# A change to a kernel

A Trainium2 kernel in raw Bass. Each change is traced through the code before it is run; then its result is given, and at the end why.

## The inputs

From the reference program:

~~~python
D_MODEL = 1024
BATCH = 1
SEQ = 256
DEPTH = 4
HEAD_DIM = 128
N_HEADS = D_MODEL // HEAD_DIM
N_DIFF_HEADS = D_MODEL // (2 * HEAD_DIM)
D_FF = 2816
ROPE_THETA = 500000.0
ROT_DIM = HEAD_DIM // 4
Q_BLOCK = 128
N_MIXERS = 3
EPS = 1e-6
NEG = -1e30
SB_NEG = -1e4
N_SB = (DEPTH + 2) // 3
N_DIFF = (DEPTH + 1) // 3
N_FOX = DEPTH // 3
kernel_name = "hybrid_sb_diff_fox_macaron"
F32 = jnp.float32
_drawn_inputs = setup_inputs
def setup_inputs(seed: int = 0) -> dict:
    key = jax.random.key(seed)
    ks = jax.random.split(key, 13)
    D, F = D_MODEL, D_FF
    x = jax.random.normal(ks[0], (BATCH, SEQ, D), F32)
    norm_g = 1.0 + 0.02 * jax.random.normal(ks[1], (DEPTH, 3, D), F32)
    final_g = 1.0 + 0.02 * jax.random.normal(ks[2], (D,), F32)
    ffn_w_gate = jax.random.normal(ks[3], (DEPTH, 2, D, F), F32) * D ** -0.5
    ffn_w_up = jax.random.normal(ks[4], (DEPTH, 2, D, F), F32) * D ** -0.5
    ffn_w_down = jax.random.normal(ks[5], (DEPTH, 2, F, D), F32) * F ** -0.5
    w_qkv = jax.random.normal(ks[6], (DEPTH, D, 3 * D), F32) * D ** -0.5
    w_o = jax.random.normal(ks[7], (DEPTH, D, D), F32) * D ** -0.5
    diff_lambda = 0.1 * jax.random.normal(ks[8], (N_DIFF, 4, HEAD_DIM), F32)
    diff_subln_g = 1.0 + 0.02 * jax.random.normal(ks[9], (N_DIFF, 2 * HEAD_DIM), F32)
    fox_w_f = jax.random.normal(ks[10], (N_FOX, D, N_HEADS), F32) * 0.5 * D ** -0.5
    fox_b_f = 2.0 + 0.1 * jax.random.normal(ks[11], (N_FOX, N_HEADS), F32)
    return {"x": x, "norm_g": norm_g, "final_g": final_g,
            "ffn_w_gate": ffn_w_gate, "ffn_w_up": ffn_w_up, "ffn_w_down": ffn_w_down,
            "w_qkv": w_qkv, "w_o": w_o,
            "diff_lambda": diff_lambda, "diff_subln_g": diff_subln_g,
            "fox_w_f": fox_w_f, "fox_b_f": fox_b_f}
def setup_inputs(seed=0):
    import zlib
    import numpy as np
    out = dict(_drawn_inputs(seed))
    spreads = {}
    factors = {'final_g': 7.805, 'diff_subln_g': 14.876, 'fox_b_f': 31.064, 'fox_w_f': 8.0}
    for name, (base, spread) in spreads.items():
        noise = np.random.default_rng([zlib.crc32(name.encode()), seed]).standard_normal(out[name].shape)
        drawn = base * np.exp(spread * noise) if base else spread * noise
        out[name] = __import__('jax').numpy.asarray(drawn.astype(out[name].dtype))
    for name, factor in factors.items():
        out[name] = (out[name] * factor).astype(out[name].dtype)
    return out
~~~

## The kernel

This version passes the check below. Parts that the changes do not touch are left out, as marked.

~~~python
import math
from contextlib import ExitStack
import numpy as np
import concourse.bass as bass
from concourse import mybir
F32 = mybir.dt.float32
F32R = mybir.dt.float32r
ALU = mybir.AluOpType
ACT = mybir.ActivationFunctionType
AX_X = mybir.AxisListType.X
P = 128
D, T, FF, DEPTH = 1024, 256, 2816, 4
HD = 128
DT = D // P
TB = T // P
COLS = 256
# ... lines 17 to 23 stand in the diff
ATT_CHUNKS = 4 * PAIRS
CHUNKS = DEPTH * (2 * FFN_CHUNKS + ATT_CHUNKS)
NORMS = 3 * DEPTH + 1
# ... lines 27 to 30 left out
FIRST_KS = DT // 2
EARLY_LOADS = 20
CONSTS = 6
# ... lines 34 to 40 stand in the diff
NEG = -1e30
TRI = T + P
ROWS = slice(0, P), slice(P, TRI)
STICK, DIFF, FOX = range(3)
# ... lines 45 to 49 left out
C_END = 1920
HALVES_SWAPPED = [(i + ROT // 2) % ROT for i in range(ROT)]
# ... lines 52 to 72 stand in the diff
    a = np.arange(P)
    c[:, C_ONES:C_ONES + P] = 1.0
# ... lines 75 to 80 left out
    for at, mask in ((C_STRICT_T, strict), (C_CAUSAL, causal)):
# ... lines 82 to 86 left out
    for at, f, sign in ((C_COS, np.cos, 1.0), (C_SIN, np.sin, -1.0)):
        c[0:half, at:at + T] = sign * f(ang)
        c[half:ROT, at:at + T] = f(ang)
    return c
def phases():
    out, chunk, ffn = [], 0, 0
    for layer in range(DEPTH):
        for part in range(3):
            att = part == 1
            out.append((layer, 3 * layer + part, chunk, att, layer if att else ffn))
# ... lines 97 to 130 stand in the diff
    with ExitStack() as ctx:
        def sb(name, shape, dt=F32):
            return ctx.enter_context(nc.sbuf_tensor(name, shape, dt))
        def sem(name):
            return ctx.enter_context(nc.semaphore(name))
# ... lines 136 to 144 left out
        w_lo = sb("w_lo", [P, RING, CHUNK], F32R)
        x = sb("x", [P, TB, D])
        xg = sb("xg", [P, 2, DT, T], F32R)
        m_hi = sb("m_hi", [P, 4, T], F32R)
        m_lo = sb("m_lo", [P, 4, T], F32R)
        with ExitStack() as form_ctx:
            scratch_r = form_ctx.enter_context(nc.sbuf_tensor("scratch_r", [P, 4, 2 * TRI], F32R))
            wide_r = form_ctx.enter_context(nc.sbuf_tensor("wide_r", [P, DT * TRI], F32R))
# ... lines 153 to 158 stand in the diff
        cst = sb("cst", [P, C_END])
        gain = sb("gain", [P, NORMS, DT])
        r_row = sb("r_row", [P, T])
        sums = sb("sums", [P, 2, TB])
        final_gain = sb("final_gain", [P, D])
        mean = sb("mean", [P, TB])
        r_col = sb("r_col", [P, TB])
        half_neg = sb("half_neg", [P, TB])
# ... lines 167 to 175 left out
        lam_e = sb("lam_e", [P, 2])
        lam = sb("lam", [P, 2])
        subln = sb("subln", [P, 2])
        subln_s = sb("subln_s", [P, 2])
        wf = sb("wf", [P, DT, 8])
        wf_parts = sb("wf_parts", [P, DT, 16], F32R)
        bf = sb("bf", [P, 8])
        fg = sb("fg", [P, 4, TB, 8])
# ... lines 184 to 190 stand in the diff
        hi_ready = sem("hi_ready")
        lo_ready = sem("lo_ready")
        top_used = sem("top_used")
# ... lines 194 to 196 left out
        xg_hi_ready, xg_ready = sem("xg_hi_ready"), sem("xg_ready")
        squares_ready = sem("squares_ready")
# ... lines 199 to 205 stand in the diff
        pair_silu_ready, pair_h_ready = sem("pair_silu_ready"), sem("pair_h_ready")
        silu_ready, h_ready, h_psum = sem("silu_ready"), sem("h_ready"), sem("h_psum")
        h_hi_ready, h_split = sem("h_hi_ready"), sem("h_split")
        down_used = sem("down_used")
# ... lines 210 to 248 left out
        attn = work[:, 2:4, 0:TRI]
        last_gained = wide_flat[:, 0:HALF_D]
# ... lines 251 to 257 stand in the diff
        cum_rows = scratch_flat[0:8, 8 * T:9 * T]
        cum_dram = nc.dram_tensor("cum_rows", (8, T), F32, kind="Internal").ap()
# ... lines 260 to 265 stand in the diff
            return wide_flat[:, i * HALF_D:(i + 1) * HALF_D]
        S1, S2, S3, S4 = 1, 0, 4, 2
        def token_hi(i):
            if i in (S1, S2):
                at = 0 if i == S1 else 2
                return scratch_r[:, at:at + 2, 2 * T:2 * TRI]
            at = 5 if i == S3 else 3
            return wide_r[:, at * HALF_D:(at + 1) * HALF_D]
        def token_part(i, k):
            at = 0 if i == S1 else 2 if i == S2 else 5 if i == S3 else 3
# ... lines 276 to 282 left out
        def down(w, c):
# ... lines 284 to 290 left out
        def xg_part(part, bank):
            return part[:, bank // TB * FIRST_KS:(bank // TB + 1) * FIRST_KS, bank % TB * P:(bank % TB + 1) * P]
        def banks_of(n):
            return (0, 2, 1, 3) if n == NORMS - 1 else (0, 1, 2, 3)
# ... lines 295 to 301 stand in the diff
            return w[:, c % RING, :].rearrange("p (k n) -> p k n", k=FIRST_KS)
        def slot_free(eng, c):
# ... lines 304 to 306 left out
            layer, n, c0, att, no = [p for p in phases() if p[2] <= c][-1]
            what, j = (ATT_ORDER if att else FFN_ORDER)[c - c0]
            if (what, j) in (("down", UNITS - 1), ("o", PAIRS - 1)):
                eng.wait_ge(acc_ready, BANKS * (n + 1))
            elif what == "top":
                eng.wait_ge(top_used, no * len(PLAIN) + PLAIN.index(j) + 1)
            elif what == "bottom":
                eng.wait_ge(gu_psum, (no * len(PLAIN) + PLAIN.index(j)) * TB + 2)
# ... lines 315 to 321 stand in the diff
                eng.wait_ge(out_used, layer * (PAIRS - 1) + j + 1)
            else:
                eng.wait_ge(qk_psum, 2 * (layer * PAIRS + j) + (what == "k") + 1)
        block = ctx.enter_context(nc.Block())
        @block.sync
        def _(sp):
            def load(i):
# ... lines 329 to 335 stand in the diff
                if half == 0:
                    sp.dma_start(gain[:], gains).then_inc(gain_loaded, 16)
            for i in range(1, RAW):
                load(i)
            sp.dma_start(cst[:, 0:C_IDENT], consts[:, 0:C_IDENT]).then_inc(ones_loaded, 16)
            for i in range(RAW, EARLY_LOADS):
                load(i)
            for tile, source in ((cst[:, C_LATER:], consts[:, C_LATER:]), (lam_q[:], lam_in), (subln[:], subln_in),
                                 (wf[:], wf_in), (bf[:], bf_in), (final_gain[:], final_in)):
                sp.dma_start(tile, source).then_inc(const_loaded, 16)
            for i in range(EARLY_LOADS, len(LOADS)):
                load(i)
            for i, bank in enumerate(banks_of(NORMS - 1)):
                cols = slice(bank // TB * HALF_D, (bank // TB + 1) * HALF_D)
                if i == BANKS - 1:
                    sp.wait_ge(last_ready, 1)
                    sp.dma_start(out[:, bank % TB, cols], last_gained).then_inc(stored, 16)
                else:
                    sp.wait_ge(y_ready, i + 1)
                    sp.dma_start(out[:, bank % TB, cols], x_part(bank)).then_inc(stored, 16)
            sp.wait_ge(stored, 16 * BANKS)
        @block.gpsimd
        def _(pool):
# ... lines 359 to 361 left out
            for n in range(NORMS - 1):
                pool.wait_ge(mean_ready, n + 1)
                nc.gpsimd.tensor_tensor(r_col[:, 0:1], mean[:, 0:1], half_neg[:, 0:1], ALU.pow)
                nc.gpsimd.tensor_tensor(r_col[:, 1:2], mean[:, 1:2], half_neg[:, 1:2], ALU.pow).then_inc(r_col_ready, 1)
# ... lines 366 to 375 left out
        def _(act):
# ... lines 377 to 381 left out
            def hi(c):
                what, no, j, place, count = USES[c]
# ... lines 384 to 390 stand in the diff
                if half == 0:
                    act.wait_ge(raw_half_loaded, 16)
                    nc.scalar.activation(w_hi[:, 0, 0:HALF], raw[:, 0, 0:HALF], ACT.Copy).then_inc(hi_half_ready, 1)
                else:
                    act.wait_ge(raw_loaded[0], 16)
                    nc.scalar.activation(w_hi[:, 0, HALF:], raw[:, 0, HALF:], ACT.Copy).then_inc(hi_ready, 1)
                    split[0] = 1
            def split_to(c):
                while split[0] <= min(c, CHUNKS - 1):
                    hi(split[0])
                    split[0] += 1
            def ffn(layer, n, c0, _, f):
                split_to(c0 + (4 if n else 3))
                def hidden_hi(s):
                    u = f * UNITS + s
                    act.wait_ge(h_psum, u + 1)
                    nc.scalar.activation(m_hi[:, u % 2 * 2:u % 2 * 2 + 2, :], halves(hidden_bank(s)),
                                         ACT.Copy).then_inc(h_hi_ready, 1)
# ... lines 409 to 413 left out
                def silu(s, tb):
                    act.wait_ge(gu_psum, (f * len(PLAIN) + PLAIN.index(s)) * TB + tb + 1)
                    nc.scalar.activation(hidden_source(s)[tb], unit_bank(s, tb)[:, 0:COLS], ACT.Silu,
                                         scale=r_col[:, tb:tb + 1]).then_inc(silu_ready, 1)
                def plain_step(s):
                    if s == 0:
                        act.wait_ge(r_col_ready, n + 1)
                        silu(0, 0)
                        silu(0, 1)
                        split_to(c0 + 5)
                        token_sums_hi()
# ... lines 425 to 469 stand in the diff
                    elif s in SEVEN:
                        pair_step(s)
                split_to(c0 + FFN_CHUNKS + 3)
            def attention(layer, n, c0, _, kind):
                first = layer * PAIRS
                kind = KINDS[layer]
                def values(j):
# ... lines 477 to 481 left out
                    nc.scalar.activation(v[:, tb, half * HALF_D:(half + 1) * HALF_D], work[:, V_BANK[j], :],
                                         ACT.Identity, scale=r_col[:, tb:tb + 1]).then_inc(v_ready, 1)
# ... lines 484 to 592 left out
            def next_input(n):
# ... lines 594 to 612 left out
                else:
# ... lines 614 to 617 left out
                    nc.scalar.activation(last_gained, last_gained, ACT.Identity,
                                         scale=r_col[:, 1:2]).then_inc(last_ready, 1)
            act.dma_start(cst[:, C_IDENT:C_LATER], consts[:, C_IDENT:C_LATER]).then_inc(ident_loaded, 16)
            for half in range(2):
                part = slice(half * HALF, (half + 1) * HALF)
                act.dma_start(raw[:, 0, part], stream[0, :, part]).then_inc(raw_loaded[0] if half else raw_half_loaded, 16)
# ... lines 624 to 630 left out
        def _(dve):
# ... lines 632 to 637 left out
            def lo(c):
                place = USES[c][3]
                dve.wait_ge(hi_ready, c + 1)
                nc.vector.tensor_tensor(w_lo[:, c % RING, :], raw_at(place), w_hi[:, c % RING, :].bitcast(F32),
                                        ALU.subtract).then_inc(lo_ready, 1)
# ... lines 643 to 666 stand in the diff
                    dve.wait_ge(hi_half_ready, 1)
                    nc.vector.tensor_tensor(w_lo[:, 0, 0:HALF], raw[:, 0, 0:HALF], w_hi[:, 0, 0:HALF].bitcast(F32),
                                            ALU.subtract).then_inc(lo_half_ready, 1)
                else:
                    dve.wait_ge(hi_ready, 1)
                    nc.vector.tensor_tensor(w_lo[:, 0, HALF:], raw[:, 0, HALF:], w_hi[:, 0, HALF:].bitcast(F32),
                                            ALU.subtract).then_inc(lo_ready, 1)
                    split[0] = 1
            def split_to(c):
                while split[0] <= min(c, CHUNKS - 1):
                    lo(split[0])
                    split[0] += 1
            def norm_mean(n):
                dve.wait_ge(squares_ready, BANKS * (n + 1))
                nc.vector.scalar_tensor_tensor(out=mean[:], in0=sums[:, 0, :], scalar=EPS, in1=sums[:, 1, :],
                                               op0=ALU.add, op1=ALU.add).then_inc(mean_ready, 1)
# ... lines 683 to 691 left out
            def ffn(layer, n, c0, _, f):
                def hidden_lo(s):
                    u = f * UNITS + s
                    dve.wait_ge(h_hi_ready, u + 1)
                    nc.vector.tensor_tensor(m_lo[:, u % 2 * 2:u % 2 * 2 + 2, :], halves(hidden_bank(s)),
                                            m_hi[:, u % 2 * 2:u % 2 * 2 + 2, :].bitcast(F32),
                                            ALU.subtract).then_inc(h_split, 1)
# ... lines 699 to 701 left out
                def late_token_sums():
# ... lines 703 to 705 left out
                    nc.vector.tensor_tensor(token_sum(S4), token_sum(2), token_sum(S2), ALU.subtract).then_inc(token_sums_ready, 1)
# ... lines 707 to 713 left out
                def token_sums_lo(parts):
                    for i in parts:
# ... lines 716 to 720 left out
                        nc.vector.tensor_tensor(low, value, high.bitcast(F32), ALU.subtract).then_inc(token_lo_ready, 1)
                def gated(s, tb):
                    dve.wait_ge(silu_ready, (f * len(PLAIN) + PLAIN.index(s)) * TB + tb + 1)
                    nc.vector.scalar_tensor_tensor(out=hidden_source(s)[tb], in0=unit_bank(s, tb)[:, COLS:2 * COLS],
                                                   scalar=r_col[:, tb:tb + 1], in1=hidden_source(s)[tb], op0=ALU.mult,
                                                   op1=ALU.mult).then_inc(h_ready, 1)
                def hidden_of(s, i, place, tb):
                    dve.wait_ge(pair_silu_ready, 4 * (f * len(SEVEN) + SEVEN.index(s)) + i)
                    nc.vector.scalar_tensor_tensor(out=place[:, 0:COLS], in0=place[:, COLS:2 * COLS],
                                                   scalar=r_col[:, tb:tb + 1], in1=place[:, 0:COLS], op0=ALU.mult,
                                                   op1=ALU.mult).then_inc(pair_h_ready, 1)
                def plain_step(s):
                    if s == 0:
                        dve.wait_ge(r_col_ready, n + 1)
                        gated(0, 0)
                        gated(0, 1)
                        if n:
                            early_token_sums()
# ... lines 739 to 797 stand in the diff
                    elif s in SEVEN:
                        pair_step(s)
                split_to(c0 + FFN_CHUNKS + 2)
            def attention(layer, n, c0, _, kind):
# ... lines 802 to 811 left out
                if layer == 0:
                    lp = lam_q[:].rearrange("p (a b) -> p a b", b=2)
                    nc.vector.tensor_tensor(lam_p[:], lp[:, :, 0], lp[:, :, 1], ALU.mult).then_inc(lam_in_ready, 1)
                if layer == 0:
                    dve.wait_ge(wf_hi_ready, 1)
                    nc.vector.tensor_tensor(wf_lo, wf[:], wf_hi.bitcast(F32), ALU.subtract).then_inc(wf_ready, 1)
# ... lines 818 to 1072 left out
            def final_output(tb, half):
                dve.wait_ge(r_col_ready, NORMS + tb)
                part = x_part(TB * half + tb)
# ... lines 1076 to 1087 left out
        def _(pe):
# ... lines 1089 to 1128 left out
            def ffn(layer, n, c0, _, f):
                def gate_up(u, tb, c, ks):
                    tokens = slice(tb * P, (tb + 1) * P)
                    for k in ks:
                        ins = product(unit_bank(u, tb), xg_hi[:, k, tokens], xg_lo[:, k, tokens],
                                      wide_chunk(w_hi, c)[:, k % FIRST_KS, :], wide_chunk(w_lo, c)[:, k % FIRST_KS, :],
                                      start=k == 0, stop=k == DT - 1)
                    return ins
                top, bottom = range(FIRST_KS), range(FIRST_KS, DT)
# ... lines 1138 to 1149 left out
                def very_first_step(u):
# ... lines 1151 to 1171 left out
                    pe.wait_ge(lo_ready, 1)
                    gate_up_rest(u, 0, c0, (2, 3))
                    gate_up_rest(u, 1, c0, (2, 3)).then_inc(top_used, 1)
# ... lines 1175 to 1178 left out
                    pe.wait_ge(lo_ready, 2)
                    for tb in range(TB):
                        pe.wait_ge(xg_ready, 3 + tb)
                        gate_up_rest(u, tb, c0 + 1, bottom).then_inc(gu_psum, 1)
                def first_step(u):
                    turn_part(n, 2)
                    pe.wait_ge(lo_ready, c0 + 1)
# ... lines 1186 to 1189 left out
                    gate_up(u, 1, c0, top).then_inc(top_used, 1)
                def quarter(bank, part, c, first, last):
                    pe.wait_ge(lo_ready, c + 1)
                    for k in range(FIRST_KS):
                        a_hi, a_lo = part(k)
                        ins = product(work[:, bank, :], a_hi, a_lo, wide_chunk(w_hi, c)[:, k, :], wide_chunk(w_lo, c)[:, k, :],
                                      start=first and k == 0, stop=last and k == FIRST_KS - 1, skip=True)
                    ins.then_inc(part_psum, 1)
                def pair_step(s):
                    p, q = f * len(SEVEN) + SEVEN.index(s), c0 + FFN_ORDER.index(("b11", s))
# ... lines 1200 to 1247 stand in the diff
                        gate_up(s, 1, c, top).then_inc(top_used, 1)
                        hidden(s - 1)
                    c = c0 + FFN_ORDER.index(("bottom", s))
                    pe.wait_ge(lo_ready, c + 1)
                    for tb in range(TB):
# ... lines 1253 to 1265 stand in the diff
                    pe.wait_ge(h_ready, (f * len(PLAIN) + PLAIN.index(s)) * TB + 2)
                    for t in range(2):
                        for tb in range(TB):
                            ins = nc.tensor.transpose(hidden_bank(s)[:, t * T + tb * P:t * T + (tb + 1) * P],
                                                      hidden_source(s)[tb][:, t * P:(t + 1) * P], ident)
                    ins.then_inc(h_psum, 1)
                def unit_down(s, banks=(0, 1, 2, 3)):
                    u, c = f * UNITS + s, c0 + FFN_ORDER.index(("down", s))
                    pe.wait_ge(lo_ready, c + 1)
                    pe.wait_ge(h_split, u + 1)
                    return contract_pair(c, u % 2 * 2, s == 0, banks)
                def last_down():
                    u, c = f * UNITS + UNITS - 1, c0 + FFN_CHUNKS - 1
                    pe.wait_ge(lo_ready, c + 1)
                    pe.wait_ge(h_split, u + 1)
# ... lines 1281 to 1287 left out
            def attention(layer, n, c0, _, kind):
# ... lines 1289 to 1317 left out
                def forget_logit(tb, k):
                    tokens = slice(tb * P, (tb + 1) * P)
                    at = tb * 16
# ... lines 1321 to 1352 left out
                def mixed(b):
# ... lines 1354 to 1402 left out
                def apart_squares():
                    pe.wait_ge(osq_ready, PAIRS)
                    for tb in range(TB):
                        for h in range(2):
                            at = h * T + tb * P
# ... lines 1408 to 1481 left out
                before, between = ((0,), (1,)) if kind == STICK else ((0, 1), (2,)) if kind == DIFF else ((0,), (1,))
# ... lines 1483 to 1495 left out
def kernel(x, norm_g, final_g, ffn_w_gate, ffn_w_up, ffn_w_down, w_qkv, w_o,
# ... lines 1497 to 1501 left out
    stream = np.empty((len(LOADS), P, CHUNK), np.float32)
# ... lines 1503 to 1506 left out
    quarter = lambda w, i: wide_rows(w[half(i % 2), half(i // 2)])
    both = lambda a, b, i, u: wide_rows(np.concatenate([w[half(i), u * COLS:(u + 1) * COLS] for w in (a, b)], 1))
    chunks = []
    for what, layer, part, j, _, _ in LOADS:
# ... lines 1511 to 1524 left out
        stream[c] = chunk
# ... lines 1526 to 1544 left out
~~~

## The check

Each version is built for the chip and then run in the instruction-level simulator with its race detector on. The run must end, and the outputs must be finite and agree with the reference within bounds. A version can fail by a data race, a semaphore race, a deadlock, NaN or inf, wrong values, a read of memory that it has not written, or a refusal by the build. The simulator fills memory that was never written with NaN and refuses most reads of bytes that still belong to an earlier tile.

## Change 1, to the kernel above

~~~diff
--- before.py
+++ after.py
@@ -17,7 +17,7 @@
 CHUNK = DT * COLS
 HALF = CHUNK // 2
 UNITS = FF // COLS
-SEVEN = 2, 5, 8
+SEVEN = 3, 5, 7, 9
 PLAIN = [s for s in range(UNITS) if s not in SEVEN and s - 1 not in SEVEN]
 PAIRS = D // COLS
 FFN_CHUNKS = 3 * UNITS + 3 * len(SEVEN)
@@ -34,7 +34,8 @@
 IDLE_TURNS = 20
 IDLE_BETWEEN = 8
 RAW = 4
-DMA_SCRATCH = 8192
+ROLES = {s: ((3, 2, 1, 0), (1, 0, 3, 2))[i % 2] for i, s in enumerate(SEVEN)}
+DMA_SCRATCH = 2048
 RING = 6
 SCALE = HD ** -0.5
 EPS = 1e-6
@@ -52,21 +53,28 @@
 ATT_ORDER = ([("v", 0), ("v", 1), ("q", 0), ("k", 0), ("v", 2), ("v", 3), ("q", 1), ("k", 1)]
              + [x for j in range(2, PAIRS) for x in (("q", j), ("k", j), ("o", j - 2))]
              + [("o", PAIRS - 2), ("o", PAIRS - 1)])
-FORMS = "t1", "t3", "t2", "t4"
+FORMS = "t1", "t2", "t3", "t4"
 PARTS = "b11", "t1", "t2", "b21", "t3", "t4", "b22"
-PAIR_ORDER = *PARTS[:5], "down", *PARTS[5:]
+FIRST_PAIR = "b11", "t1", "t2", "b21", "t3", "down", "t4", "b22"
+NEXT_PAIR = "b11", "t1", "t2", "t3", "b21", "down", "down_next", "t4", "b22"
+LAST_PAIR = "b11", "t1", "t2", "t3", "b21", "down", "t4", "b22"
+def pair_order(s):
+    return FIRST_PAIR if s == SEVEN[0] else LAST_PAIR if s == SEVEN[-1] else NEXT_PAIR
+def part_number(s, what):
+    return [x for x in pair_order(s) if x in PARTS].index(what) + 1
 def ffn_order():
     order = []
-    for s in range(UNITS):
-        if s in SEVEN:
-            order += [(what, s - (what == "down")) for what in PAIR_ORDER]
-        elif s - 1 in SEVEN:
-            continue
-        elif s - 2 in SEVEN:
-            order += [("top", s), ("bottom", s), ("down", s - 2), ("down", s - 1)]
-        else:
-            order += [("top", s), ("bottom", s)] + [("down", s - 1)] * (s > 0)
-    return order + [("down", UNITS - 1)]
+    for s in PLAIN:
+        order += [("top", s), ("bottom", s)] + [("down", s - 1)] * (s > 0)
+    downs = PLAIN[-1]
+    for s in SEVEN:
+        for what in pair_order(s):
+            if what in PARTS:
+                order.append((what, s))
+            else:
+                order.append(("down", downs))
+                downs += 1
+    return order + [("down", s) for s in range(downs, UNITS)]
 FFN_ORDER = ffn_order()
 def constants():
     c = np.zeros((P, C_END), np.float32)
@@ -97,34 +105,33 @@
             chunk += ATT_CHUNKS if att else FFN_CHUNKS
             ffn += not att
     return out
-SUMS, EXTRA = RAW, RAW + 1
+SLOTS = RAW + 2
 def plan():
-    uses, loads, users, places = [], [], [], {}
+    uses, loads = [], []
+    freed, filled = [(-1, None)] * SLOTS, [0] * SLOTS
+    def load(what, layer, n, j, slots, until, release):
+        place = min(slots, key=lambda i: freed[i][0])
+        filled[place] += 1
+        loads.append((what, layer, n % 3, j, place, freed[place][1]))
+        freed[place] = until, release
+        return place, filled[place]
     for layer, n, c0, att, no in phases():
         order = ATT_ORDER if att else FFN_ORDER
+        if not att:
+            freed[RAW:] = [(c0 + 2, ("top", no * len(PLAIN) + 1))] * 2
         for w, (what, j) in enumerate(order, c0):
-            p = no * len(SEVEN) + SEVEN.index(j) if what in PARTS else None
-            if what in ("t1", "t4"):
-                uses.append((what, no, j, SUMS, None))
-            elif what == "t2":
-                uses.append((what, no, j, *places["b11"]))
-            elif what == "b22":
-                uses.append((what, no, j, EXTRA, p + 1))
-            elif what == "t3":
-                uses.append((what, no, j, *places["b12"]))
+            if what == "b11":
+                c = {part: c0 + order.index((part, j)) for part in PARTS}
+                last_form = len(FORMS) * (no * len(SEVEN) + SEVEN.index(j) + 1)
+                homes = {part: load(part, layer, n, j, range(SLOTS), until, release) for part, until, release in (
+                    ("b11", c["t3"], ("lo", c["t3"] + 1)), ("b12", c["b21"] + 1.5, ("form", last_form)),
+                    ("b22", c["b22"], ("lo", c["b22"] + 1)), ("b21", c["t4"], ("lo", c["t4"] + 1)))}
+            if what in PARTS:
+                home = homes[{"t1": "b12", "t2": "b12", "t3": "b11", "t4": "b21"}.get(what, what)]
             else:
-                uses.append((what, no, j, len(users) % RAW, len(users) // RAW + 1))
-            for load in ("b12",) if what == "t1" else () if what in FORMS or what == "b22" else (what,):
-                r = len(users)
-                places[load] = r % RAW, r // RAW + 1
-                loads.append((load, layer, n % 3, j, r % RAW, users[r - RAW] if r >= RAW else None))
-                users.append(("form", len(FORMS) * (p + 1)) if load in ("b11", "b21") else
-                             ("lo", c0 + order.index(("t3", j)) + 1) if load == "b12" else ("lo", w + 1))
-            if what == "t1":
-                earlier = SEVEN.index(j) - 1
-                loads.append(("b22", layer, n % 3, j, EXTRA,
-                              ("top", no * len(PLAIN) + 1) if earlier < 0 else
-                              ("lo", c0 + order.index(("b22", SEVEN[earlier])) + 1)))
+                mixed = not att and ("b11", SEVEN[0]) in order[:w - c0] and j < SEVEN[-1]
+                home = load(what, layer, n, j, range(SLOTS if mixed else RAW), w, ("lo", w + 1))
+            uses.append((what, no, j, *home))
     return uses, loads
 USES, LOADS = plan()
 def trunk(nc, stream, x_in, gains, consts, lam_in, subln_in, wf_in, bf_in, final_in, out):
@@ -153,6 +160,7 @@
         scratch = sb("scratch", [P, 4, 2 * TRI])
         wide = sb("wide", [P, DT, TRI])
         pair_h = sb("pair_h", [P, COLS])
+        odd_parts = sb("odd_parts", [P, 4 * T + COLS])
         idle_in = pair_h[:, 0:P]
         with ExitStack() as cst_ctx:
             cst_r = cst_ctx.enter_context(nc.sbuf_tensor("cst_r", [P, C_END], F32R))
@@ -184,7 +192,7 @@
         cum_col = sb("cum_col", [P, TB, 8])
         acc = ctx.enter_context(nc.psum_tensor("acc", [P, 4, 512], F32))
         work = ctx.enter_context(nc.psum_tensor("work", [P, 4, 512], F32))
-        raw_loaded = [sem(f"raw_loaded{i}") for i in range(RAW)]
+        raw_loaded = [sem(f"raw_loaded{i}") for i in range(SLOTS)]
         ones_loaded = sem("ones_loaded")
         ident_loaded, const_loaded, gain_loaded = sem("ident_loaded"), sem("const_loaded"), sem("gain_loaded")
         x_loaded = sem("x_loaded0"), sem("x_loaded1")
@@ -199,7 +207,7 @@
         mean_ready, r_col_ready = sem("mean_ready"), sem("r_col_ready")
         r_diag_ready, r_row_psum, r_row_ready = sem("r_diag_ready"), sem("r_row_psum"), sem("r_row_ready")
         gu_psum = sem("gu_psum")
-        b22_loaded, form_ready = sem("b22_loaded"), sem("form_ready")
+        form_ready = sem("form_ready")
         token_sums_ready, token_hi_ready, token_lo_ready = (
             sem("token_sums_ready"), sem("token_hi_ready"), sem("token_lo_ready"))
         part_psum, part_copied, pair_sums_ready = sem("part_psum"), sem("part_copied"), sem("pair_sums_ready")
@@ -251,7 +259,8 @@
         s_a, s_b, s_c = (scratch[:, i, :].rearrange("p (h c) -> p h c", h=2) for i in range(3))
         s_c_lo, s_c_hi = (scratch_r[:, i, :].rearrange("p (h c) -> p h c", h=2) for i in (1, 3))
         head_out = scratch[:, 3, 0:2 * T]
-        first_part, second_part, first_sum = (scratch[:, i, 0:2 * T] for i in range(3))
+        parts_even = [scratch[:, i, 0:2 * T] for i in range(3)]
+        parts_odd = [scratch[:, 3, 0:2 * T], *(odd_parts[:, i * 2 * T:(i + 1) * 2 * T] for i in range(2))]
         h_first, h_sb = ([scratch[:, i, tb * COLS:(tb + 1) * COLS] for tb in range(TB)] for i in (0, 3))
         scratch_flat = scratch[:].rearrange("p a b -> p (a b)")
         cum_wide = scratch_flat[:, 0:8 * T].rearrange("p (h t) -> p h t", h=8)
@@ -260,6 +269,8 @@
         both = lambda a: a.unsqueeze(1).broadcast_to([a.shape[0], 2, a.shape[1]])
         flat = lambda a: a.rearrange("p a b -> p (a b)")
         halves = lambda ap: ap.rearrange("p (h t) -> p h t", h=2)
+        def pair_tiles(p):
+            return (*(parts_odd if p % 2 else parts_even), odd_parts[:, 4 * T:4 * T + COLS] if p % 2 else pair_h[:])
         def raw_at(place):
             return raw[:, place, :] if place < RAW else extra[:, place - RAW, :]
         def token_sum(i):
@@ -295,7 +306,13 @@
         def unit_bank(s, tb):
             return work[:, (TB if s == 1 else 0) + tb, :]
         def hidden_bank(s):
-            return work[:, 0 if s == 0 else 3 if s - 1 in SEVEN else 2, :]
+            if s in PLAIN:
+                return work[:, (0, 2, 0)[s], :]
+            if s == SEVEN[-1]:
+                return work[:, ROLES[s][2], :]
+            if s == UNITS - 1:
+                return work[:, ROLES[SEVEN[-1]][0], :]
+            return work[:, ROLES[s][0] if s in SEVEN else ROLES[s - 1][1], :]
         def hidden_source(s):
             return h_first if s == 0 else h_sb
         def wide_chunk(w, c):
@@ -315,7 +332,7 @@
             elif what == "down":
                 eng.wait_ge(down_used, no * (UNITS - 1) + j + 1)
             elif what in PARTS:
-                eng.wait_ge(part_psum, (no * len(SEVEN) + SEVEN.index(j)) * len(PARTS) + PARTS.index(what) + 1)
+                eng.wait_ge(part_psum, (no * len(SEVEN) + SEVEN.index(j)) * len(PARTS) + part_number(j, what))
             elif what == "v":
                 eng.wait_ge(v_psum, layer * PAIRS + j // 2 * 2 + 2)
             elif what == "o":
@@ -329,7 +346,7 @@
                 place, free = LOADS[i][4:]
                 if free is not None:
                     sp.wait_ge({"lo": lo_ready, "form": form_ready, "top": top_used}[free[0]], free[1])
-                sp.dma_start(raw_at(place), stream[i]).then_inc(b22_loaded if place == EXTRA else raw_loaded[place], 16)
+                sp.dma_start(raw_at(place), stream[i]).then_inc(raw_loaded[place], 16)
             for half in range(2):
                 cols = slice(half * HALF_D, (half + 1) * HALF_D)
                 sp.dma_start(x[:, :, cols], x_in[:, :, cols]).then_inc(x_loaded[half], 16)
@@ -384,7 +401,7 @@
                 if what in FORMS:
                     act.wait_ge(form_ready, (no * len(SEVEN) + SEVEN.index(j)) * len(FORMS) + FORMS.index(what) + 1)
                 else:
-                    act.wait_ge(b22_loaded if place == EXTRA else raw_loaded[place], 16 * count)
+                    act.wait_ge(raw_loaded[place], 16 * count)
                 slot_free(act, c)
                 nc.scalar.activation(w_hi[:, c % RING, :], raw_at(place), ACT.Copy).then_inc(hi_ready, 1)
             def first_hi(half):
@@ -425,45 +442,61 @@
                         return
                     if s == 1:
                         hidden_hi(0)
-                    else:
-                        split_to(c0 + FFN_ORDER.index(("down", s - 1)) + 1)
-                        hidden_hi(s - 2)
-                        hidden_hi(s - 1)
-                    if s == UNITS - 1:
-                        silu(s, 0)
-                        silu(s, 1)
-                        split_to(c0 + FFN_CHUNKS + 1)
-                        hidden_hi(s)
+                        silu(1, 0)
+                        silu(1, 1)
+                        split_to(c0 + 7)
                         return
+                    hidden_hi(1)
                     q = c0 + FFN_ORDER.index(("b11", s + 1))
+                    split_to(q)
+                    silu(s, 0)
                     split_to(q + 1)
-                    silu(s, 0)
                     silu(s, 1)
-                    split_to(q + 4)
+                    split_to(q + 2)
                 def pair_step(s):
                     p, q = f * len(SEVEN) + SEVEN.index(s), c0 + FFN_ORDER.index(("b11", s))
+                    u_bank, w_bank, z_bank, _ = ROLES[s]
+                    first_part, second_part, first_sum, last_h = pair_tiles(SEVEN.index(s))
+                    t4 = q + pair_order(s).index("t4")
                     def copied(part, bank, place):
                         act.wait_ge(part_psum, len(PARTS) * p + part)
                         nc.scalar.activation(place, work[:, bank, :], ACT.Copy).then_inc(part_copied, 1)
-                    def pair_silu(i, place, tb):
-                        act.wait_ge(pair_sums_ready, 3 * p + i)
+                    def pair_silu(s, i, place, tb):
+                        act.wait_ge(pair_sums_ready, 3 * (f * len(SEVEN) + SEVEN.index(s)) + i)
                         nc.scalar.activation(place[:, 0:COLS], place[:, 0:COLS], ACT.Silu,
                                              scale=r_col[:, tb:tb + 1]).then_inc(pair_silu_ready, 1)
-                    copied(1, 1, first_part)
-                    hidden_hi(s - 1)
-                    split_to(q + 5)
-                    copied(2, 3, second_part)
-                    copied(3, 1, first_sum)
-                    split_to(q + 7)
-                    pair_silu(1, first_part, 0)
-                    split_to(q + 9)
-                    pair_silu(2, second_part, 1)
-                    split_to(q + 10)
-                    act.wait_ge(part_psum, len(PARTS) * p + 6)
-                    nc.scalar.activation(pair_h[:], work[:, 1, 0:COLS], ACT.Silu,
+                    if s == SEVEN[0]:
+                        copied(1, u_bank, first_part)
+                        split_to(q + 3)
+                        hidden_hi(s - 1)
+                        split_to(q + 4)
+                        copied(3, u_bank, first_sum)
+                        copied(2, w_bank, second_part)
+                        split_to(t4)
+                    else:
+                        before = SEVEN[SEVEN.index(s) - 1]
+                        split_to(q + 3)
+                        copied(1, u_bank, first_part)
+                        pair_silu(before, 3, pair_tiles(SEVEN.index(before))[2], 0)
+                        split_to(q + 5)
+                        copied(3, u_bank, first_sum)
+                        copied(2, w_bank, second_part)
+                        hidden_hi(s - 2)
+                        hidden_hi(s - 1)
+                        split_to(t4)
+                    pair_silu(s, 1, first_part, 0)
+                    split_to(t4 + 1)
+                    pair_silu(s, 2, second_part, 1)
+                    split_to(t4 + 3 if s < SEVEN[-1] else t4 + 2)
+                    act.wait_ge(part_psum, len(PARTS) * p + part_number(s, "t4"))
+                    nc.scalar.activation(last_h, work[:, u_bank, 0:COLS], ACT.Silu,
                                          scale=r_col[:, 1:2]).then_inc(pair_silu_ready, 1)
-                    split_to(q + 11)
-                    pair_silu(3, first_sum, 0)
+                    if s == SEVEN[-1]:
+                        pair_silu(s, 3, first_sum, 0)
+                        split_to(t4 + 4)
+                        hidden_hi(s)
+                        split_to(t4 + 6)
+                        hidden_hi(s + 1)
                 for s in range(UNITS):
                     if s in PLAIN:
                         plain_step(s)
@@ -643,24 +676,27 @@
             def form(what, q):
                 no, j = USES[q][1:3]
                 p = no * len(SEVEN) + SEVEN.index(j)
-                place = {part: USES[q + PAIR_ORDER.index(part)][3] for part in PAIR_ORDER}
-                b11, b12, b21, b22 = (raw_at(place[part]) for part in ("b11", "t3", "b21", "b22"))
+                at = {part: q + pair_order(j).index(part) for part in PARTS}
+                b11, t1, b21, b22 = (raw_at(USES[at[part]][3]) for part in ("b11", "t1", "b21", "b22"))
+                formed = len(FORMS) * p + FORMS.index(what)
+                def loaded(part):
+                    dve.wait_ge(raw_loaded[USES[at[part]][3]], 16 * USES[at[part]][4])
                 if what == "t1":
-                    if j == SEVEN[0]:
-                        dve.wait_ge(top_used, no * len(PLAIN) + 1)
-                    dve.wait_ge(raw_loaded[place["t3"]], 16 * USES[q + PAIR_ORDER.index("t3")][4])
-                    ins = nc.vector.tensor_tensor(raw_at(SUMS), b12, b11, ALU.subtract)
+                    loaded("b11")
+                    loaded("t1")
+                    ins = nc.vector.tensor_tensor(t1, t1, b11, ALU.subtract)
+                elif what == "t2":
+                    loaded("b22")
+                    dve.wait_ge(lo_ready, at["t1"] + 1)
+                    ins = nc.vector.tensor_tensor(t1, b22, t1, ALU.subtract)
                 elif what == "t3":
-                    dve.wait_ge(b22_loaded, 16 * (p + 1))
-                    ins = nc.vector.tensor_tensor(b12, b22, b12, ALU.subtract)
-                elif what == "t2":
-                    dve.wait_ge(form_ready, len(FORMS) * p + 2)
-                    dve.wait_ge(lo_ready, q + 1)
-                    ins = nc.vector.tensor_tensor(b11, b12, b11, ALU.add)
+                    dve.wait_ge(form_ready, formed)
+                    dve.wait_ge(lo_ready, at["b11"] + 1)
+                    ins = nc.vector.tensor_tensor(b11, t1, b11, ALU.subtract)
                 else:
-                    dve.wait_ge(form_ready, len(FORMS) * p + 3)
-                    dve.wait_ge(lo_ready, q + PAIR_ORDER.index("t1") + 1)
-                    ins = nc.vector.tensor_tensor(raw_at(SUMS), b21, b11, ALU.subtract)
+                    dve.wait_ge(form_ready, formed)
+                    dve.wait_ge(lo_ready, at["b21"] + 1)
+                    ins = nc.vector.tensor_tensor(b21, b21, t1, ALU.subtract)
                 ins.then_inc(form_ready, 1)
             def first_lo(half):
                 if half == 0:
@@ -739,59 +775,79 @@
                         late_token_sums()
                         split_to(c0 + 5)
                         return
-                    if s == UNITS - 1:
-                        split_to(c0 + FFN_CHUNKS - 1)
-                        hidden_lo(s - 2)
-                        hidden_lo(s - 1)
-                        gated(s, 0)
-                        gated(s, 1)
-                        split_to(c0 + FFN_CHUNKS + 1)
-                        hidden_lo(s)
-                        return
-                    q = c0 + FFN_ORDER.index(("b11", s + 1))
                     if s == 1:
                         token_sums_lo((0, 1))
                         hidden_lo(0)
                         token_sums_lo((2,))
-                        form("t1", q)
-                    else:
-                        form("t1", q)
-                        split_to(q)
-                        hidden_lo(s - 2)
-                        hidden_lo(s - 1)
+                        split_to(c0 + 6)
+                        gated(1, 0)
+                        gated(1, 1)
+                        split_to(c0 + 7)
+                        return
+                    q = c0 + FFN_ORDER.index(("b11", s + 1))
+                    hidden_lo(1)
+                    form("t1", q)
+                    split_to(q)
+                    gated(s, 0)
+                    split_to(q + 1)
+                    form("t2", q)
+                    gated(s, 1)
                     form("t3", q)
-                    form("t2", q)
-                    gated(s, 0)
-                    gated(s, 1)
-                    split_to(q + 4)
-                    if s > 1:
-                        hidden_lo(s)
-                    form("t4", q)
+                    split_to(q + 2)
                 def pair_step(s):
                     p, q = f * len(SEVEN) + SEVEN.index(s), c0 + FFN_ORDER.index(("b11", s))
-                    def summed(i, place, part, bank):
-                        dve.wait_ge(part_copied, 3 * p + i)
-                        dve.wait_ge(part_psum, len(PARTS) * p + part)
+                    u_bank, w_bank, z_bank, _ = ROLES[s]
+                    first_part, second_part, first_sum, last_h = pair_tiles(SEVEN.index(s))
+                    t4 = q + pair_order(s).index("t4")
+                    more = s < SEVEN[-1]
+                    def summed(s, i, place, part, bank):
+                        p = f * len(SEVEN) + SEVEN.index(s)
+                        dve.wait_ge(part_copied, 3 * p + (1 if i == 1 else 3))
+                        dve.wait_ge(part_psum, len(PARTS) * p + part_number(s, part))
                         nc.vector.tensor_tensor(place, work[:, bank, :], place, ALU.add).then_inc(pair_sums_ready, 1)
                     if s == SEVEN[0]:
                         hidden_lo(s - 1)
-                    split_to(q + 5)
-                    if s == SEVEN[0]:
+                        split_to(q + 4)
+                        form("t4", q)
+                        summed(s, 1, first_part, "b21", z_bank)
+                        split_to(q + 5)
+                        hidden_of(s, 1, first_part, 0)
                         token_sums_lo((3,))
-                    summed(1, first_part, 4, 0)
-                    split_to(q + 6)
-                    hidden_of(s, 1, first_part, 0)
-                    summed(2, second_part, 5, 1)
-                    split_to(q + 8)
+                    else:
+                        before = SEVEN[SEVEN.index(s) - 1]
+                        sum_before = pair_tiles(SEVEN.index(before))[2]
+                        form("t2", q)
+                        form("t3", q)
+                        summed(before, 3, sum_before, "b22", ROLES[before][1])
+                        split_to(q + 2)
+                        hidden_of(before, 4, sum_before, 0)
+                        split_to(q + 4)
+                        hidden_lo(s - 2)
+                        hidden_lo(s - 1)
+                        split_to(q + 5)
+                        form("t4", q)
+                        split_to(t4 - 1)
+                        summed(s, 1, first_part, "b21", z_bank)
+                    split_to(t4)
+                    if s > SEVEN[0]:
+                        hidden_of(s, 1, first_part, 0)
+                    summed(s, 2, second_part, "t3", u_bank)
+                    if more:
+                        form("t1", t4 + 2)
                     hidden_of(s, 2, second_part, 1)
-                    split_to(q + 9)
+                    split_to(t4 + 2)
                     dve.wait_ge(pair_silu_ready, 4 * p + 3)
-                    nc.vector.scalar_tensor_tensor(out=pair_h[:], in0=work[:, 1, COLS:2 * COLS], scalar=r_col[:, 1:2],
-                                                   in1=pair_h[:], op0=ALU.mult, op1=ALU.mult).then_inc(pair_h_ready, 1)
-                    split_to(q + 10)
-                    summed(3, first_sum, 7, 3)
-                    split_to(q + 11)
-                    hidden_of(s, 4, first_sum, 0)
+                    nc.vector.scalar_tensor_tensor(out=last_h, in0=work[:, u_bank, COLS:2 * COLS], scalar=r_col[:, 1:2],
+                                                   in1=last_h, op0=ALU.mult, op1=ALU.mult).then_inc(pair_h_ready, 1)
+                    if more:
+                        split_to(t4 + 3)
+                    else:
+                        summed(s, 3, first_sum, "b22", w_bank)
+                        hidden_of(s, 4, first_sum, 0)
+                        split_to(t4 + 4)
+                        hidden_lo(s)
+                        split_to(t4 + 5)
+                        hidden_lo(s + 1)
                 for s in range(UNITS):
                     if s in PLAIN:
                         plain_step(s)
@@ -1200,48 +1256,59 @@
                     block_of = lambda tb, half: lambda k: tuple(
                         w[:, half * FIRST_KS + k, tb * P:(tb + 1) * P] for w in (xg_hi, xg_lo))
                     sum_of = lambda i: lambda k: token_part(i, k)
-                    if s - 1 > 1:
-                        pe.wait_ge(h_ready, (f * len(PLAIN) + PLAIN.index(s - 1)) * TB + 2)
-                    quarter(1, block_of(0, 0), q, True, False)
-                    hidden(s - 1)
+                    at = lambda what: q + pair_order(s).index(what)
+                    u_bank, w_bank, z_bank, _ = ROLES[s]
+                    if s > SEVEN[0]:
+                        pe.wait_ge(pair_sums_ready, 3 * (p - 1) + 1)
+                    quarter(u_bank, block_of(0, 0), at("b11"), True, False)
                     if s == SEVEN[0]:
+                        hidden(s - 1)
                         pe.wait_ge(token_lo_ready, BANKS * f + 3)
-                    quarter(3, sum_of(S1), q + 1, True, False)
+                    quarter(w_bank, sum_of(S1), at("t1"), True, False)
                     pe.wait_ge(part_copied, 3 * p + 1)
-                    quarter(1, sum_of(S2), q + 2, False, False)
-                    quarter(0, block_of(0, 1), q + 3, True, True)
-                    pe.wait_ge(part_copied, 3 * p + 3)
-                    quarter(1, sum_of(S3), q + 4, False, False)
-                    unit_down(s - 1).then_inc(down_used, 1)
+                    quarter(u_bank, sum_of(S2), at("t2"), False, False)
+                    if s == SEVEN[0]:
+                        quarter(z_bank, block_of(0, 1), at("b21"), True, True)
+                        pe.wait_ge(part_copied, 3 * p + 2)
+                        quarter(u_bank, sum_of(S3), at("t3"), False, False)
+                        unit_down(s - 1).then_inc(down_used, 1)
+                    else:
+                        pair_hidden(p - 1, s - 2)
+                        pair_hidden(p - 1, s - 1)
+                        pe.wait_ge(part_copied, 3 * p + 2)
+                        quarter(u_bank, sum_of(S3), at("t3"), False, False)
+                        pe.wait_ge(h_split, f * UNITS + s - 1)
+                        quarter(z_bank, block_of(0, 1), at("b21"), True, True)
+                        unit_down(s - 2).then_inc(down_used, 1)
+                        if s < SEVEN[-1]:
+                            unit_down(s - 1).then_inc(down_used, 1)
                     pe.wait_ge(pair_sums_ready, 3 * p + 2)
-                    quarter(1, block_of(1, 1), q + 6, False, True)
+                    quarter(u_bank, block_of(1, 1), at("t4"), False, True)
                     if s == SEVEN[0]:
                         pe.wait_ge(token_lo_ready, BANKS * (f + 1))
-                    quarter(3, sum_of(S4), q + 7, False, True)
+                    quarter(w_bank, sum_of(S4), at("b22"), False, True)
+                    if s == SEVEN[-1]:
+                        pair_hidden(p, s)
+                        unit_down(s - 1).then_inc(down_used, 1)
+                        pair_hidden(p, s + 1)
+                        unit_down(s).then_inc(down_used, 1)
                 def pair_hidden(p, s):
                     second = s - 1 in SEVEN
+                    first_part, second_part, first_sum, last_h = pair_tiles(p % len(SEVEN))
                     pe.wait_ge(pair_h_ready, 4 * p + (4 if second else 3))
                     for t in range(2):
                         for tb in range(TB):
-                            h = (first_sum, second_part)[tb] if second else (first_part, pair_h)[tb]
+                            h = (first_sum, second_part)[tb] if second else (first_part, last_h)[tb]
                             ins = nc.tensor.transpose(hidden_bank(s)[:, t * T + tb * P:t * T + (tb + 1) * P],
                                                       h[:, t * P:(t + 1) * P], ident)
                     ins.then_inc(h_psum, 1)
                 def plain_step(s):
                     c = c0 + FFN_ORDER.index(("top", s))
-                    after = s - 2 in SEVEN
                     if s == 0 and n == 0:
                         very_first_step(s)
                         return
                     if s == 0:
                         first_step(s)
-                    elif after:
-                        p = f * len(SEVEN) + SEVEN.index(s - 2)
-                        pe.wait_ge(lo_ready, c + 1)
-                        pe.wait_ge(pair_sums_ready, 3 * p + 1)
-                        gate_up(s, 0, c, top)
-                        pe.wait_ge(pair_h_ready, 4 * p + 3)
-                        gate_up(s, 1, c, top).then_inc(top_used, 1)
                     else:
                         pe.wait_ge(lo_ready, c + 1)
                         gate_up(s, 0, c, top)
@@ -1253,13 +1320,6 @@
                         if s == 0:
                             pe.wait_ge(xg_ready, BANKS * n + 3 + tb)
                         gate_up(s, tb, c, bottom).then_inc(gu_psum, 1)
-                        if after and tb == 0:
-                            pair_hidden(p, s - 2)
-                            pair_hidden(p, s - 1)
-                    if after:
-                        unit_down(s - 2).then_inc(down_used, 1)
-                    if s == UNITS - 1:
-                        hidden(s)
                     if s:
                         unit_down(s - 1).then_inc(down_used, 1)
                 def hidden(s):
~~~

### Trace

1. Hunks in order.
- `SEVEN` becomes 3, 5, 7, 9. UNITS = 2816/256 = 11, so `PLAIN` = units neither in SEVEN nor following one = 0, 1, 2 (4, 6, 8, 10 follow). `FFN_CHUNKS` = 33 + 12 = 45.
- `ROLES` gives PSUM banks per pair; `DMA_SCRATCH` 8192 to 2048.
- `FORMS` is reordered t1, t2, t3, t4; pair orders become FIRST/NEXT/LAST; `ffn_order` is rewritten.
- `plan` allots six raw slots dynamically; `SLOTS` semaphores replace `b22_loaded`.
- `odd_parts` [P, 1280] fp32 is new, 5120 bytes per partition.
- `pair_tiles`, `hidden_bank`, `slot_free`, `load`, `hi` follow.
- ACT, DVE and PE step functions are rewritten.

2. Order count. PLAIN gives top0, bottom0, top1, bottom1, down0, top2, bottom2, down1: 8 entries (0 to 7). Pair 3 holds 8 entries (8 to 15), with down2. Pairs 5 and 7 hold 9 each (16 to 24, 25 to 33), with down3, down4 and down5, down6. Pair 9 holds 8 (34 to 41), with down7. Then down8, down9, down10: 42 to 44. Total 45 = `FFN_CHUNKS`. `last_down` uses c0+44 and the pair's `unit_down(s - 1)`, `unit_down(s)` for s=9 use 42 and 43. This closes.

3. Algebra of the forms. Old: t1 = b12−b11; t3 = b22−b12; t2 = b11+t3; t4 = b21−t2. New: t1 = b12−b11 in b12's slot; t2 = b22−t1 = b22−b12+b11, the same; t3 = t2... the code does `b11 = t1_slot − b11`, which holds t2−b11 = b22−b12, the same; t4 = `b21 − t1_slot` = b21−t2, the same. Each quarter still multiplies S1 with t1, S2 with t2, S3 with t3, S4 with t4. The Winograd sums are unchanged.

4. Form waits. `formed` = 4p + index: t3 waits form_ready ≥ 4p+2 (t1, t2 done); t4 waits 4p+3. t2 overwrites the t1 slot after lo_ready ≥ at[t1]+1, whose lo and, through `hi_ready`, hi both read it. t3 overwrites b11 after its lo. t2 reads b22 after `loaded`. t1 waits both slots. Is t2's read of t1's DVE result ordered? lo(t1) waits hi(t1), which waits form_ready 4p+1. This closes.

5. Does DVE order avoid waiting on itself? First pair, q = c0+8. plain_step(2): form t1; split_to(q) does lo through b11; split_to(q+1) does lo t1; form t2 waits lo ≥ q+2, met; form t3 waits lo ≥ q+1, met; split_to(q+2) does lo t2. In pair_step(3): split_to(q+4) does b21 (q+3) and t3 (q+4); form t4 needs lo ≥ q+4, met. split_to(q+5) is down2, t4 index q+6 by split_to(t4), then split_to(t4+2) = b22 and the next b11 (c0+16). Before that, form t1 for pair 5 at t4+2 = c0+16, right. split_to(t4+3) does t1 of pair 5. Next pair: form t2 needs lo ≥ q+2, met; t3 met; split_to(q+2) t2, split_to(q+4) t3 and b21; form t4 good. t4 index = q+7; t4+2 = q+9 = next q. This closes.

6. Plan slots. Release and loads: at b11 the four parts are loaded with `until` values. b12's release is form 4(p+1), which comes after t4 reads t1_slot. But lo of t2 must also have read it: lo(t2) precedes t4 in DVE program order and waited for hi(t2). b11's release is lo at t3, b22's lo at b22, b21's lo at t4. b11's `until` c[t3] covers the home of t3. Slot counts: `filled` is cumulative per slot. Attention uses only slots below RAW. At each FFN, freed[4:6] is reset to (c0+2, top, no*3+1): what of previous readers of slots 4 and 5? The prior FFN's readers finished before the next FFN's first top was used, since `top_used` of no*3+1 follows lo of c0, after all previous lo in DVE order. Slots 4 and 5 are `extra`, possibly aliasing something; its definition is left out. Previously EXTRA and SUMS were both gated by the first top too.

7. Load order on sync versus use. Loads are queued in `loads` order; a load waiting for a release later than a use of a later load could block. The pair's four loads are appended at b11's index: order b11, b12, b22, b21. First pair, indices: `mixed` is false until b11 of pair 3 appears in order[:w−c0], so plain chunks use slots 0 to 3. Chunks c0..c0+7 use four slots in FIFO turns (each takes the earliest `until`): relative chunk r in slot r mod 4 for the first FFN. At b11, freed: slots 0 to 3 have 4, 5, 6, 7; slots 4 and 5 have 2. b11 takes slot 4, b12 slot 5, b22 slot 0 (until 4), b21 slot 1 (until 5). New untils: slot4 = t3 12, slot5 = b21+1.5 = 12.5, slot0 = 15, slot1 = 14. down2 (13), mixed, picks slot 2 (6). Then pair 5 (q=16): slots 2:13, 3:7, 4:12, 5:12.5, 0:15, 1:14. b11 takes 3, b12 takes 4 (release lo t3), b22 takes 5 (form 4), b21 takes 2 (lo 13 +1). New: 3 → t3 19; 4 → 21.5; 5 → b22 24; 2 → t4 23. down3 (21) takes 1 (14, lo t4+1), down4 (22) takes 0 (lo b22+1 =16). Pair 7 (q=25): 3:19, 4:21.5, 1:21, 0:22, 2:23, 5:24. b11→3, b12→1 (lo 22), b22→4 (form 8), b21→0 (lo 23).
Form t1 of pair 5 runs on DVE after split_to(t4) of pair 3 = lo ≥ 15; it needs slots 3 and 4 only; both released. t2 of pair 5 needs b22 in slot 5, released by form 4: done. For pair 7, form t1 precedes lo b22 (24), after lo t4 (23); needs b11 (lo 20) and b12 (lo 22): downs 21, 22 precede. Fine. Then down5, down6 (30, 31): remaining slots 2:23→ and 5:24, released by lo 24 and 25. Pair 9 (q=34): 3:28, 1:30.5, 4:33, 0:32, 2:30, 5:31: b11→3, b12→2 (30), b22→1 (form 12), b21→5 (31). down7 mixed→0 (32, lo 33); downs 8, 9, 10 not below SEVEN[-1]=9 for 9 and 10; down8 is mixed. All released earlier in order. No cycle.

8. ACT hi order against the ring of 6. `slot_free` for c ≥ 6 waits for PE's consumption of c−6. First pair: plain_step(1) split_to(c0+7), so hi through 7 needs chunk 1 used. plain_step(2): hidden_hi(1), split_to(q) (chunk 8, frees at chunk 2: top1), silu(2,0), split_to(q+1) (9 needs chunk 3), silu, split_to(q+2) (10 needs chunk 4, down0). pair_step(3): `copied(1)` waits PE b11; split_to(q+3) (11 needs 5: top2; fine); hidden_hi(2); split_to(q+4) (12 needs 6); copied 3, copied 2; split_to(t4): 14 needs 8, b11 done. pair_silu 1 waits sums 1; split_to(t4+1)=15 needs 9; split_to(t4+3) = 17 needs 11 (b21). Fine.
But hi(7) is down1 in plain_step(1); needs chunk 1 (bottom0) consumed, fine.

9. Does ACT's hi(8) wait on a DVE form? b11 has no form; hi(9) waits t1, formed in DVE plain_step(2) after hidden_lo(1). hidden_lo(1) waits h_hi_ready, from ACT hidden_hi(1), from PE hidden(1). PE: where does hidden(1) run? In plain_step, the visible context `hidden(s - 1)` runs in plain_step(s) after the tops, so hidden(1) in plain_step(2). ACT hidden_hi(1) precedes silu(2,·), PE hidden(1) precedes gu bottoms. hidden(1) waits h_ready 2·(index+1), from DVE gated(1). ACT silu(1) sits in plain_step(1). Good.

10. hi(10)=t2: form t2 waits lo ≥ q+2, and hi(10) follows silu(2,1). DVE gated(2,0) waits silu(2,0), which ACT issues after hi(8), before hi(9). DVE split_to(q) needs hi 8 only. Then split_to(q+1) needs hi(9). Then form t2, gated(2,1) after silu(2,1). No cycle.

11. PE pair 3 with `part_copied`. ROLES[3] = (3,2,1,0): u=3, w=2, z=1. b11 into bank 3 (unit 2 occupies `unit_bank(2)` = work 0 and 1, since TB only for s==1). Unit 1 used banks 2, 3; hidden_bank(1) is bank 2, hidden_bank(2) bank 0, hidden_bank(0) bank 0. Bank 3 was read by gated(1,1), and hidden(1) waited on that h_ready. Bank 2: t1 quarter overwrites hidden 1 after unit_down(1) waited h_split ≥ 2 (hidden_lo(1)), and that follows hidden_hi. Bank 0: hidden(2) after h_ready of unit 2. Bank 1: b21 after that too. Hidden(1) into bank 2 after unit 1's gated. Unit 0's hidden in bank 0 versus gate_up(2) in bank 0: hidden(0) is in plain_step(1), and top2 would precede hidden_lo(0)? PE plain_step(1) ends with unit_down(0), which waits h_split ≥ 1. Closed.

12. Part numbers. Pair 3: b11 1, t1 2, t2 3, b21 4, t3 5, t4 6, b22 7. ACT copied(3, u) then copied(2, w): part_copied 1 is first_part, 2 is first_sum, 3 second_part. PE waits copied+1 before t2 into bank u, +2 before t3: right for first_sum. `summed(1)` waits copied 1, adds z; `summed(2, "t3", u)` waits copied 3; adds bank u to second_part. PE waits sums +2 before t4 overwrites bank u: right. PSUM accumulation of t2 on b11 in bank u, t3, t4: `start` False. b22 onto bank w accumulates on t1; ACT's copied(2,w) must precede: PE's wait sums 2, whose DVE wait was copied 3. Closed. But is the old math kept? first_part = b11 part + b21 part; first_sum = bank u after t2 = b11+t2 then later + bank w (t1+t4-type); second_part = copy of w (t1), plus bank u after t3; last_h = bank u after t4. Old: second_part was bank 3 copied after t1, plus bank 1 after t3 (part 5); first_sum bank 1 after part 3, plus bank 3. Same.

13. Next pairs: order b11, t1, t2, t3, b21: numbers 1, 2, 3, 4, 5; t4 6, b22 7. Banks for s=5: (1,0,3,2): u=1, w=0, z=3. b11 into bank 1 requires summed(3, 1, z=1) done: PE waits pair_sums 3(p−1)+1. Bank 0 for t1 holds hidden 2: consumed by unit_down(2), h_split. Pair 3's bank 3 (u) is last read by last_h ops (silu and DVE); bank 2 (w) by summed(before, 3). PE then does pair_hidden(p−1, 3) into ROLES[3][0] = bank 3 after pair_h ≥ 4(p−1)+3, and pair_hidden(4) into ROLES[3][1] = bank 2 after +4. These waits cover bank 3 (last_h third) and bank 2. Then b21 into z = bank 3 waits h_split ≥ f·11 + s−1 = 4 units, i.e. hidden_lo of units 0 to 3: hidden 3 in bank 3 has been split, so free. Closed. Next s=7: (3,2,1,0): u=3. Bank 3 held z of 5: sums wait +1. w=2 held hidden 4: unit_down(4) waited h_split ≥ 5. z=1: hidden 5 in ROLES[5][0]=1; wait h_split ≥ 6 covers unit 5. For s=9: (1,0,3,2), u=1 was z of 7; same.

14. The p parity: pair_tiles takes `SEVEN.index(s)` for ACT and DVE, and `p % len(SEVEN)` with len 4 for PE: the same. Tiles alternate. parts_odd uses scratch[:,3,0:512], same bytes as h_sb (slot 3). Unit 2's h_sb read by hidden(2) transposes before pair 5's copied(1) writes: copied(1) of pair 5 waits PE part, after hidden(2). Unit 1 also uses h_sb; silu(2,0) overwrites after? It waits gu_psum of unit 2, after hidden(1). The even tile scratch 0 holds h_first (unit 0): first_part of pair 3 written after hidden(0). Scratch_r token sums use columns from 2T on: disjoint from 0:2T.
Pair 7's copied(1) rewrites scratch 0 of pair 3, read by PE pair_hidden before pair 7's b11. Closed. last_h odd = odd_parts[4T:4T+256], within 1280.

15. Pair-silu order for the next pair: ACT pair_silu(before, 3, …) waits sums 3p+3 of the earlier pair; DVE `summed(before,3)` comes after form t2, t3 of this pair. Form t2 waits b22 loaded and lo t1. form t3 only lo. No dependence on that silu. `hidden_of(before, 4)` waits pair_silu 4(p−1)+4: ACT order is silu 1, 2, last_h third, then this as fourth: 4. DVE writes h 1, 2, last 3, then fourth. ACT reaches it after split_to(q+3): hi through t3 (q+3), which needs form t3: before summed in DVE. And copied(1) needs PE b11, needing lo(q). Ring: hi(q+3)=19 needs chunk 13 consumed (down2); done before t4 on PE. For pair 7, q=25: hi(28) needs 22 = down4, before t4. Good.
DVE split_to(q+2) then needs hi(q+2), issued earlier.

16. ACT then split_to(q+5): chunk q+4 b21 and q+5 down. hi(q+5)=21 needs chunk 15 (b22 of pair 3). Fine. copied(3), copied(2) wait PE t2, t1, then hidden_hi(s−2), (s−1): PE pair_hidden follows t2. PE t3 waits part_copied+2, before hidden_hi on ACT: fine. Then PE waits h_split for b21: DVE split_to(q+4) before hidden_lo: hi issued already. m_hi slots u%2: hidden_hi(3) rewrites slot 1 used by unit 1; hidden_hi(4) rewrites slot 0 used by unit_down(2). Does hidden_hi(s−1) wait? u=4 uses parity of f·11; unit 2's down on PE ran in pair 3 before the pair_hidden transposes, and h_psum follows on PE in order. For pair 7: hidden_hi(5), (6) follow downs 3, 4 run in pair 5. For pair 9: likewise. At the end: pair_hidden(9) after unit_down(7); slot of 9 is that of 7: h_psum is incremented after the down(7). Unit 10 after down 8 likewise. At pair 9, units 7, 8 after downs 5, 6. Closed.

17. split_to(t4) on ACT: t4=q+7 needs chunk q+1 consumed; chunk q+6 needs q. Then silu 1, etc; split_to(t4+3)=q+10 needs q+4 = b21. ACT there precedes the t4 silu. Form t1 for the next pair on DVE follows summed(2), before hidden_of(2): ACT hi(q+10) waits form t1: DVE reaches it after hidden_of(s,1) and summed 2, needing silu 1 only. hidden_of(2) needs silu 2, issued before. Good.
DVE split_to(t4+2) then waits silu 3: needs hi(q+9), fine; PE t4 needs lo(t4), done by split_to(t4). PE b22 lo(t4+1) done. The load of next b12 for t1 is released earlier, step 7.

18. Last pair, q=34: t4 = q+6=40. DVE: split_to(t4−1)=39, summed, split_to(40), split_to(42). ACT split_to(t4+2)=42 needs chunk 36 (t2): fine. Then silu for last_h, silu 4 waits summed 3 from DVE: follows. Split_to(t4+4)=44 needs chunk 38 = b21. hidden_hi(9) waits PE pair_hidden(9), waits pair_h 3. hidden_bank(9) = ROLES[9][2] = z = 3, free after summed 1. hidden 10 bank 1 = u, read by last_h op, done before (pair_h 4). ACT split_to(t4+6)=46 = next phase's chunks c0+45, +46: slots c−6 = 39, 40: down7 and t4. down7 at 39 is consumed by PE after b21 (order: b21 at 38, down7 at 39), before t4. Fine. Hidden_hi(10) then. DVE split_to(t4+5)=45: hi 45 done. Their raw loads: attention slots 0 to 3 released by lo ≤ 42ish or form 16; fine. `split_to(c0+FFN_CHUNKS+3)` outside remains.

19. Ring for next attention: hi(c0+48) needs chunk 42 (down8), consumed by PE before last_down; ACT issues it after hidden_hi(10). Good. `slot_free` for down UNITS−1 uses acc_ready, and for down uses down_used no·10+j+1: downs in order 0..9 increment one by one. Good.

20. First FFN early state: with `EARLY_LOADS` 20, loads 1 to 19 precede const loads on the sync queue. Load 20 order: plain 8, then 4 parts (8–11), down2 (12), pair 5's four (13–16), down3 (17), down4 (18), pair 7 b11 (19). Sync waits the release for load 19: slot 3 freed by lo(19)+1 = lo_ready 20 in pair 5. Constants needed before then? const_loaded covers C_LATER, lam, subln, wf, bf, final_gain: attention. What waits on const_loaded in the FFN is left out; identity and ones load elsewhere. Before, load 19 also lay mid-FFN (old first pair at index 5 on). If wf_hi split is in the first FFN's left-out lines, it could not be told; attention holds `wf_hi_ready`.
The first six load slots: b11 in slot 4 waits top_used ≥ 1, by very_first_step: occurs after lo 1. Load 8 queued after loads 4–7, whose releases are lo 1–4. Good.

21. Space: odd_parts adds 5120 bytes per partition; DMA_SCRATCH falls by 6144 bytes, so the net falls. Any total cannot be formed since declarations are omitted. GpSimd's DMA scratch of 2048 is enough where DMAs are HWDGE; whether Pool issues DMAs lies in omitted lines. Semaphores: six raw against four plus b22: one more.

22. Attention's scratch use after FFN: pair 9 (odd index 3) uses scratch 3 and odd_parts, read by PE before h_psum, before attention. `idle_in` reads pair_h: idle PE matmuls at the start read pair_h; writer of it unchanged. PE idle turns reading pair_h against the ACT write of last_h: pair 3's silu follows PE parts. `work` banks in attention after hidden 10 in bank 1 and hidden 9 in bank 3: attention's V banks write after last_down, which waits h_split. The earlier end placed the last hidden in bank 2; the attention's first writes to `work` on PE occur after last_down in queue order, and h_split ≥ 11 covers all reads; all other pair banks were read before pair_h 4. Closed.

23. The very early DVE: `late_token_sums` then `token_sums_lo((3,))` is moved after hidden_of(s,1). PE waits token_lo_ready BANKS(f+1) before b22 quarter: DVE does it after hidden_of(1), which needs silu 1. ACT silu 1 follows split_to(t4), needing form t4, done. PE before that needs nothing of it. The token_hi of S4 is wide_r part 3; consumer ordering unchanged. token_hi from `token_sums_hi()` is unmoved in ACT. plain_step(1) DVE split_to(c0+6) after token sums; hi(c0+6) on ACT is after silu(1), which needs PE gu 1, needing lo of chunks 2, 3 (split_to(c0+5) earlier). hi(6) needs chunk 0 used. gated(1) then; PE down0 (chunk 4) lo done. Fine.

24. Weighing. No deadlock cycle, bank overlap or wrong operand was found. The riskiest new access is `quarter(z_bank, block_of(0, 1), …)` over the bank of unit s−2's hidden, closed by `pe.wait_ge(h_split, f * UNITS + s - 1)`. The residual doubt is omitted space totals and the race detector's view of slot reuse. The forecast is a pass.

Verdict before the run: it passes the check (chance of passing: 77 in 100).

### Result

The version passed the check.

## Why change 1 passed

A near version failed with a data race:

~~~text
PsumBankConflict: PSUM bank conflict (core 0): Activation READ(work) and the earlier PE WRITE(work) both use PSUM bank 7, partitions 0-31, and nothing orders them: the earlier instruction is PE instruction #284 and engine Activation is only synchronized with PE instructions through #272.
Prior Instruction I-6604 :  PE Matmult out=[dt.float32@work_set+1536:[[2048, 128], [1, 512]]] in=[dt.float32r@w_hi_set+9728:[[12288, 128], [1, 512]], dt.float32r@wide_r_set+384:[[3072, 128], [1, 128]]] start_tensor_calc=False stop_tensor_calc=False tile_size=(128, 128) tile_position=(0, 0)  update:S[part_psum]++1
[cut]
~~~

From that version to this one:

~~~diff
--- before.py
+++ after.py
@@ -471,6 +471,6 @@
                         hidden_hi(s - 1)
                         split_to(q + 4)
-                        copied(2, u_bank, first_sum)
-                        copied(3, w_bank, second_part)
+                        copied(3, u_bank, first_sum)
+                        copied(2, w_bank, second_part)
                         split_to(t4)
                     else:
@@ -480,6 +480,6 @@
                         pair_silu(before, 3, pair_tiles(SEVEN.index(before))[2], 0)
                         split_to(q + 5)
-                        copied(2, u_bank, first_sum)
-                        copied(3, w_bank, second_part)
+                        copied(3, u_bank, first_sum)
+                        copied(2, w_bank, second_part)
                         hidden_hi(s - 2)
                         hidden_hi(s - 1)
~~~

The pass hinges on which part each ACT copy waits for. Both `FIRST_PAIR` and the later orders put t1 second and t2 third, so `part_number` gives t1 = 2 and t2 = 3. PE accumulates t2 into `u_bank` on top of b11. `copied(3, u_bank, first_sum)` waits `part_psum` ≥ 7p+3, after the t2 quarter's last matmul. `copied(2, w_bank, second_part)` needs only t1. PE then waits `part_copied` 3p+2 before t3 writes `u_bank`, so reading and rewriting are ordered both ways.

The near version swapped the numbers: `copied(2, u_bank, first_sum)` waits only for t1, so ACT may read `u_bank` while t2 writes it. The message fits: `work_set+1536` is the fourth bank of `work` (3 × 512), which is `u_bank` for unit 3. `w_hi_set+9728` is 4 × 2048 + 3 × 512, that is ring place 4 and k = 3, and chunk 10, the first t2, has 10 mod 6 = 4. ACT is ordered through #272, twelve before #284: likely the end of t1. The reading instruction is cut off; likely it is that copy. The near version has the same swap in the later pairs; the message shown is about the first pair and says nothing of them.

The rule is the skill page on PSUM: two engines on one bank and quadrant must be ordered. The message applies it.

On a chip. No chip run of this version is shown, and a pass in the simulator leaves that open.

The trace in hindsight. The forecast was right. Step 12 came nearest: it numbers t1 as 2 and t2 as 3 and closes the overwrite of `u_bank` by t3. It never says that `copied(3, u_bank, first_sum)` must wait for t2's write, the point the near version broke. Step 16 does state it in passing for the later pairs: "copied(3), copied(2) wait PE t2, t1". Step 24 named the b21 quarter instead.

Step 3 is false in "S4 with t4": the code has `quarter(w_bank, sum_of(S4), at("b22"), False, True)`, and t4 goes with `block_of(1, 1)`. Step 12 repeats the slip in "t1+t4-type": `w_bank` takes t1 and then b22. The sums are still unchanged. Step 15's "form t3 only lo" is also false: t3 waits `form_ready` too, as step 4 says, but t2 comes before it in DVE's own order, so no cycle follows.

Steps 6, 20 and 21 rested partly on left-out lines. The pass settles the raw slot reuse and the constant loads for the simulator only.

To carry over. When a change reorders matmul parts that accumulate in PSUM banks, match each copy's awaited part number to the last part written into the bank it reads, as well as checking that the next part waits for the copy.
